# A change to a kernel

A Trainium2 kernel in Tile. Each change is traced through the code before it is run; then its result is given, and at the end why.

## The inputs

From the reference program:

~~~python
D_MODEL = 1024
BATCH = 1
SEQ = 256
DEPTH = 1
RET_HEADS = 4
RET_HEAD_DIM = D_MODEL // 2 // RET_HEADS
RET_WIDTH = RET_HEADS * RET_HEAD_DIM
RET_CHUNK = 128
DN_HEADS = 4
DN_HEAD_DIM = D_MODEL // 2 // DN_HEADS
DN_WIDTH = DN_HEADS * DN_HEAD_DIM
DN_CHUNK = 64
CONV_WIDTH = 4
ROPE_THETA = 10000.0
N_GROUPS = 4
EXPERTS_PER_GROUP = 8
N_EXPERTS = N_GROUPS * EXPERTS_PER_GROUP
TOP_K = 2
D_EXPERT = D_MODEL // 2
N_MOD = 6
NORM_EPS = 1e-6
IN_COLS = 4 * RET_WIDTH + 4 * DN_WIDTH + 2 * DN_HEADS
N_MIXERS = 4
EPS = 1e-6
POOL_WINDOWS = (2, 4, 8, 16)
POOL_GROUP = D_MODEL // len(POOL_WINDOWS)
S5_GROUP = 16
S5_GROUPS = D_MODEL // S5_GROUP
S5_STATE = 64
S5_DT_MIN = 1e-3
S5_DT_MAX = 1e-1
LRU_WIDTH = D_MODEL
LRU_BLOCKS = 4
LRU_BLOCK = LRU_WIDTH // LRU_BLOCKS
LRU_CONV = 4
LRU_C = 8.0
SB_HEADS = 16
SB_HEAD_DIM = D_MODEL // SB_HEADS
SB_Q_BLOCK = 128
FFN_HIDDEN = 2816
FFN_CONV = 3
_drawn_inputs = setup_inputs
def setup_inputs(seed=0):
    out = dict(first_inputs(seed))
    for name, value in second_inputs(seed + 1).items():
        if name != "x":
            out[name + "_2"] = value
    return out
def setup_inputs(seed=0):
    import zlib
    import numpy as np
    out = dict(_drawn_inputs(seed))
    spreads = {}
    factors = {'norm1_w': 3.449,
     'dn_norm_w': 4.595,
     'norm2_w': 3.37,
     'b_group': 23.52,
     'b_expert': 4.678,
     'final_norm_w': 102.77,
     'norm_mix_g_2': 74.585,
     'norm_ffn_g_2': 17.694,
     'pool_b_2': 123.33,
     'ffn_conv_b_2': 34.54}
    for name, (base, spread) in spreads.items():
        noise = np.random.default_rng([zlib.crc32(name.encode()), seed]).standard_normal(out[name].shape)
        drawn = base * np.exp(spread * noise) if base else spread * noise
        out[name] = __import__('jax').numpy.asarray(drawn.astype(out[name].dtype))
    for name, factor in factors.items():
        out[name] = (out[name] * factor).astype(out[name].dtype)
    return out
~~~

## The kernel

This version passes the check below. Parts that the changes do not touch are left out, as marked.

~~~python
import math
from contextlib import ExitStack
import numpy as np
import concourse.bass as bass
import concourse.tile as tile
from concourse import mybir
F32 = mybir.dt.float32
F32R = mybir.dt.float32r
I32 = mybir.dt.int32
U32 = mybir.dt.uint32
AF = mybir.ActivationFunctionType
ALU = mybir.AluOpType
# ... lines 13 to 15 left out
D = 1024
T = 256
NE = 32
SLOTS = 64
DE = 512
FH = 2816
DH = 128
EPS = 1e-6
# ... lines 24 to 30 left out
NSPLIT = 4
# ... lines 32 to 36 left out
NFS = 4
# ... lines 38 to 44 left out
ADA = {'L1': 's4 s5', 'L2': 'e4', 'L3': 's6', 'L4': 'e5', 'L5': 's7 e6', 'E': 'e7', 'F': 's10', 'G': 'e10', 'J': 's11', 'K': 'e11'}
# ... lines 46 to 49 left out
NPOOL = (0, 1)
SCRATCH = 1024
def _consts():
# ... lines 53 to 55 left out
    a["ident"] = np.eye(128, dtype=f)
    a["ones"] = np.ones((128, 128), f)
    a["ustrict"] = (j[:, None] < j[None, :]).astype(f)
    a["iota"] = np.broadcast_to(np.arange(65, dtype=f), (128, 65))
    a["eps"] = np.full((128, 1), EPS, f)
    inv = (f(10000.0) ** (-np.arange(0, DH, 2, dtype=f) / f(DH))).astype(f)
# ... lines 62 to 80 left out
    p_["dec"] = (dec * DH ** -0.5).astype(f).reshape(128, -1)
    band = np.zeros((128, 4, 3, 128))
    for g, w in enumerate(WINDOWS):
        s, t = np.arange(T)[:, None], np.arange(T)[None, :]
        b = ((s <= t) & (s > t - w)) / np.minimum(t + 1, w) - (s == t)
        band[:, g, 0] = b[:128, :128]
        band[:, g, 1] = b[:128, 128:]
        band[:, g, 2] = b[128:, 128:]
    p_["band"] = band.astype(f).reshape(128, -1)
    def pack(d):
        off, cols, n = {}, [], 0
        for k, v in d.items():
            off[k] = (n, n + v.shape[1])
            cols.append(np.ascontiguousarray(v, dtype=f))
            n += v.shape[1]
        return np.ascontiguousarray(np.concatenate(cols, 1)), off
# ... lines 97 to 103 stand in the diff
    SM_OFF[_k] = (_n, _n + _w)
    _n += _w
NSM = _n
def layout(inp):
    f = np.float32
    g = {k: np.asarray(v) for k, v in inp.items()}
    def colT(v):
        return np.ascontiguousarray(v.reshape(-1, 128).T)
    def tiles(w, n):
        k = w.shape[0] // 128
        return np.ascontiguousarray(w.reshape(k, 128, w.shape[1] // n, n).transpose(2, 1, 0, 3))
    def rep(v):
        return np.broadcast_to(np.asarray(v).reshape(1, -1), (128, v.size))
    o = {}
    o["x"] = np.ascontiguousarray(g["x"][0])
    o["pos"] = np.ascontiguousarray(g["positions"][0].reshape(2, 128).T)
    sm = {}
    sm["cT"] = colT(g["c"][0])
    sm["n1T"] = colT(g["norm1_w"][0])
    sm["n2T"] = colT(g["norm2_w"][0])
    sm["badaT"] = colT(g["b_ada"][0])
    sm["convw"] = g["conv_w"][0].T.reshape(12, 128, 4).transpose(1, 0, 2).reshape(128, 48)
    sm["alog"] = rep(np.concatenate([g["a_log"][0]] * 2))
    sm["dt"] = rep(np.concatenate([g["dt_bias"][0]] * 2))
    sm["dnw"] = rep(g["dn_norm_w"][0])
    sm["bge"] = rep(np.concatenate([g["b_group"][0], np.full(4, -NEG, f), g["b_expert"][0]]))
# ... lines 130 to 139 stand in the diff
    ab = np.zeros((D, 32), f)
    ab[:, :8] = w_in[:, 4096:]
    o["wab"] = np.ascontiguousarray(ab.reshape(8, 128, 32).transpose(1, 0, 2))
    wr = np.zeros((D, 64), f)
    wr[:, :4] = g["w_group"][0]
    wr[:, 8:40] = g["w_expert"][0]
    o["wr"] = np.ascontiguousarray(wr.reshape(8, 128, 64).transpose(1, 0, 2))
    o["w_out"] = tiles(g["w_out"][0], 512)
    o["w1"] = np.ascontiguousarray(g["w1"][0].reshape(NE, 8, 128, DE).transpose(0, 2, 1, 3))
    o["w3"] = np.ascontiguousarray(g["w3"][0].reshape(NE, 8, 128, DE).transpose(0, 2, 1, 3))
    o["w2"] = np.ascontiguousarray(g["w2"][0].reshape(NE, 4, 128, D).transpose(0, 2, 1, 3))
    o["pool_w"] = np.ascontiguousarray(g["pool_w_2"][0].reshape(4, 2, 128, 256).transpose(2, 0, 1, 3))
    fw = g["ffn_w_in_2"][0].reshape(8, 128, 2, 11, 256).transpose(3, 1, 0, 2, 4)
    o["ffn_w_in"] = np.ascontiguousarray(fw.reshape(11, 128, 8, 512))
    fo = g["ffn_w_out_2"][0].reshape(22, 128, D).transpose(1, 0, 2)
    o["ffn_w_out"] = np.ascontiguousarray(fo)
    o["ca"], o["cf"], o["cp"], o["cd"] = CA, CF, CP, CD
    return o
def build(ctx, tc, io, out, dbg=None):
    nc = tc.nc
    V, S, G, PE = nc.vector, nc.scalar, nc.gpsimd, nc.tensor
    per = ctx.enter_context(tc.tile_pool(name="per", bufs=1))
    rings = {q: ctx.enter_context(tc.tile_pool(name="ring" + q, bufs=RING_A)) for q in "ef"}
    rings["h"] = ctx.enter_context(tc.tile_pool(name="ringh", bufs=1))
    slots = []
    pp = ctx.enter_context(tc.tile_pool(name="pp", bufs=4, space=PSUM))
    ptag = ["pa"]
    def bank(tag=None):
        return pp.tile([128, 512], F32, name="ps", tag=tag or ptag[0])
    def wload(src, k, n, q=None):
        if q is None:
            q = slots.pop(0)
            slots.append(q)
# ... lines 173 to 176 left out
    def copy(dst, src):
        _alt[0] ^= 1
        if _alt[0]:
            V.tensor_copy(dst, src)
        else:
            S.activation(dst, src, AF.Copy)
    def affine(dst, src, a, b):
# ... lines 184 to 186 left out
        else:
            S.activation(dst, src, AF.Identity, scale=a, bias=b)
    def dump(name, ap):
        if dbg is not None and name in dbg:
            nc.gpsimd.dma_start(dbg[name], ap)
    sm = per.tile([128, NSM], F32, name="sm")
    nc.sync.dma_start(sm, io["small"])
    ca = per.tile([128, CA.shape[1]], F32, name="ca")
    def smv(k):
        a, b = SM_OFF[k]
        return sm[:, a:b]
    def cav(k):
        a, b = CA_OFF[k]
        return ca[:, a:b]
    ident = cav("ident")
    eps = cav("eps")
    x1 = per.tile([128, 2, D], F32, name="x1")
    g2b = per.tile([128, D], F32, name="g2b")
# ... lines 205 to 208 left out
    def rinv(dst, ss, dim):
        S.activation(dst, ss, AF.Sqrt, scale=1.0 / dim, bias=eps)
        V.reciprocal(dst, dst)
    def rsqrt(v, scale, bias):
        V.tensor_scalar(v, v, scale, bias, op0=ALU.mult, op1=ALU.add)
        G.tensor_tensor(v, v, mhalf.to_broadcast(list(v.shape)), op=ALU.pow)
    front = ExitStack()
    fl = front.enter_context(tc.tile_pool(name="frontl", bufs=1, side="right"))
# ... lines 217 to 220 left out
    def ft(shape, name, bufs=None, tag=None, dtype=F32):
        return fp.tile(shape, dtype, name=name, tag=tag or name, **({"bufs": bufs} if bufs else {}))
# ... lines 223 to 226 left out
    def t2(shape, name):
        if ptag[0] == "pa":
            return dp.tile(shape, F32, name=name, tag="t2a", bufs=N2)
        return fp.tile(shape, F32, name=name, tag="t2b", bufs=N2B)
    def split(pool, src, shape, nm, bufs, eng=None, tag=None, heng=None):
        hi = pool.tile(shape, F32R, name=nm + "h", tag=(tag or nm) + "h", bufs=bufs)
        lo = pool.tile(shape, F32R, name=nm + "l", tag=(tag or nm) + "l", bufs=bufs)
        if heng is None:
            S.activation(hi, src, AF.Copy)
        else:
            heng.tensor_copy(hi, src)
        (eng or V).tensor_tensor(lo, src, hi.bitcast(F32), op=ALU.subtract)
        return hi, lo
    def mm3(ps, ah, al, bh, bl, first, last):
        for n, (a, b) in enumerate(((ah, bh), (ah, bl), (al, bh))):
            PE.matmul(ps, lhsT=a, rhs=b, start=first and n == 0, stop=last and n == 2)
# ... lines 243 to 252 left out
    small = {"ca": (ca, io["ca"]), "pos": (pos, io["pos"]), "x": (x1, io["x"].rearrange("(t p) d -> p t d", p=128)),
             "wab": (wab, io["wab"]), "cf": (cf, io["cf"]), "wr": (wr, io["wr"]), "dec": (dect, io["cd"])}
    pairs = [(p, nm, g) for p in range(NE // 2) for nm in ("w1", "w3", "w2") for g in range(2)]
    wt = {}
    def expert_dma(key, room, pieces):
        p, nm, g = key
        k = 4 if nm == "w2" else 8
        wt[key] = room.rearrange("p a n -> p (a n)").rearrange("p (a n) -> p a n", a=k)
        for c in range(0, k, k // pieces):
            nc.sync.dma_start(wt[key][:, c:c + k // pieces], io[nm][2 * p + g][:, c:c + k // pieces])
    def loads(names):
        for i in names.split():
            if i in small:
                nc.sync.dma_start(*small[i])
            elif i[0] == "X":
                room = rings[i[1]].tile([128, 8, 512], F32, name="wt", tag="wt")
                expert_dma(pairs[len(slots)], room, 1)
                slots.append([i[1], room])
            else:
# ... lines 272 to 274 left out
                if part:
                    if n not in d:
                        d[n] = rings[i[-1]].tile([128, 8, 512], F32, name="wt", tag="wt")
                    k = slice(int(part[0]), int(part[1]))
                    nc.sync.dma_start(d[n][:, k], io[src][n][:, k])
                else:
                    d[n] = wload(io[src][n], 8, 512, i[-1])
    loads(LOADS)
    ea = ft([128, 2, 4], "ea")
    S.activation(ea, smv("alog").rearrange("p (t h) -> p t h", t=2), AF.Exp)
    silc = ft([128, 8], "silc")
    S.activation(silc, smv("cT"), AF.Silu)
    srep = fl.tile([128, 8, 32], F32, name="srep")
    G.memset(srep, 0.0)
    V.tensor_copy(srep[:, :, 0], silc)
    mhalf = ft([128, 1], "mhalf")
    G.memset(mhalf, -0.5)
    g1b = fl.tile([128, D], F32, name="g1b")
    modTf = modT.rearrange("p a b -> p (a b)")
    def ada_steps(j, rows, side):
        w = w_ada.pop(j)
        acc = fl.tile([128, 512], F32, name="acc", tag="acc", bufs=NACC)
        if rows:
            G.tensor_tensor(acc.rearrange("p (b c) -> p b c", b=4), ident[:, None, :].to_broadcast([128, 4, 128]),
                            smv("badaT")[:, 4 * j:4 * j + 4, None].to_broadcast([128, 4, 128]), op=ALU.mult)
        if j in ADA_ACT:
            for k in range(8):
                S.activation(w[:, k, :], w[:, k, :], AF.Copy, scale=silc[:, k:k + 1])
                if k % 2:
                    G.tensor_tensor(w[:, k, :], w[:, k, :], w[:, k - 1, :], op=ALU.add)
                    if k > 1:
                        G.tensor_tensor(w[:, k, :] if k < 7 or rows else acc, w[:, k, :], w[:, k - 2, :], op=ALU.add)
                    if k == 7 and rows:
                        G.tensor_tensor(acc, acc, w[:, k, :], op=ALU.add)
                yield
        elif side:
            for k in range(8):
                c = silc[:, k:k + 1]
                if k == 0 and not rows:
# ... lines 314 to 317 left out
        else:
            ps = bank("pa")
            for kk in range(2):
                for q in range(4):
                    PE.matmul(ps[32 * q:32 * q + 32, :], lhsT=srep[:, 2 * q + kk, :], rhs=w[:, 2 * q + kk, :],
# ... lines 323 to 330 left out
    def ada_sum(j, rows=False):
        for _ in ada_steps(j, rows, False):
            pass
    def ada_cols(j):
        acc = sums.pop(j)
        ps = bank("pa")
        if j in SIDE.values():
# ... lines 338 to 340 left out
            col = ps.rearrange("p (b c) -> p b c", c=64)[:, 0:4, 0]
        else:
# ... lines 343 to 345 left out
            col = ps[:, 0:4]
# ... lines 347 to 349 left out
        ps = bank("pa")
        PE.matmul(ps, lhsT=cav("ones"), rhs=acc, start=True, stop=True)
# ... lines 352 to 365 left out
        V.tensor_scalar(n, n, MAGIC, MAGIC, op0=ALU.add, op1=ALU.subtract)
# ... lines 367 to 376 left out
    sr = trig(0.0)
    cr = trig(0.25)
    S.activation(rsn[:, :, 1, :], sr, AF.Sin)
    for hf in range(2):
# ... lines 381 to 407 left out
    for i in range(2):
# ... lines 409 to 414 left out
        hi, lo = hs_[i]
        for k2 in range(2):
            ps = bank().rearrange("p (k t) -> p k t", k=2)
            for k in range(2):
                for t in range(2):
                    kk = 4 * i + 2 * k2 + k
                    PE.transpose(ps[:, k, 128 * t:128 * t + 128], xn[t][:, 128 * kk:128 * kk + 128], ident)
            for k in range(2):
                kk = 4 * i + 2 * k2 + k
# ... lines 424 to 431 left out
        for m in range(4) if KPOOL else ():
            wh, wl = split(fl, w_in[5][:, 4 * i:4 * i + 4, 128 * m:128 * m + 128], [128, 4, 128], "w", NFS,
# ... lines 434 to 436 left out
    def transposed(dst, src, a, b):
        for k2 in range(4):
# ... lines 439 to 442 left out
            for k in range(2):
                kk = 2 * k2 + k
# ... lines 445 to 459 left out
    def conv_silu(w, off, ps=None, first=()):
        first = list(first)
        if ps is None:
            ps = [bank("pb").rearrange("p (i t) -> p i t", i=2) for m in range(2)]
            for m in range(4):
                for k4 in range(2):
                    wh, wl = first.pop(0) if first else next(w)
# ... lines 467 to 476 left out
        for m in range(4):
            c = 4 * (off + m)
            for tap in range(3):
                sh = 3 - tap
# ... lines 481 to 486 left out
        ps = bank().rearrange("p (h c) -> p h c", h=4)
# ... lines 488 to 493 left out
        ps = bank()
# ... lines 495 to 509 left out
    for kk in range(2):
# ... lines 511 to 522 left out
    V.tensor_scalar(beta, beta, 1.0, None, op0=ALU.add)
# ... lines 524 to 530 left out
    V.tensor_scalar(z1, na, 2.0, None, op0=ALU.add)
    V.reciprocal(z1, z1)
    V.tensor_tensor(z1, z1, na, op=ALU.mult)
    z2 = ft([128, 2, 4], "z2")
    V.tensor_tensor(z2, z1, z1, op=ALU.mult)
# ... lines 536 to 539 left out
    V.scalar_tensor_tensor(lnu, lnu, 1.0, z1, op0=ALU.add, op1=ALU.mult)
    V.tensor_scalar(lnu, lnu, 2.0, None, op0=ALU.mult)
    V.scalar_tensor_tensor(xa, xa, 0.0, lnu, op0=ALU.max, op1=ALU.add)
# ... lines 543 to 558 left out
        ps = bank().rearrange("p (h c) -> p h c", h=4)
        PE.matmul(ps, lhsT=cav("ones"), rhs=gm, start=True, stop=True)
# ... lines 561 to 571 left out
    V.tensor_tensor(ak, ak, beta, op=ALU.mult)
# ... lines 573 to 586 left out
        ps = b4()
# ... lines 588 to 592 left out
    ps = to_nat(yk, 0)
# ... lines 594 to 606 left out
        ps = [sixteen() for t in range(2)]
# ... lines 608 to 625 left out
    ps = [bank().rearrange("p (h c) -> p h c", c=32) for t in range(2)]
# ... lines 627 to 635 left out
    ps = [bank().rearrange("p (h c) -> p h c", c=32) for t in range(2)]
# ... lines 637 to 645 left out
    ps = [bank().rearrange("p (h c) -> p h c", c=64) for t in range(2)]
# ... lines 647 to 653 left out
    ps = [bank().rearrange("p (h c) -> p h c", c=64) for t in range(2)]
# ... lines 655 to 659 left out
    ps = [bank().rearrange("p (h c) -> p h c", c=64) for t in range(2)]
# ... lines 661 to 671 left out
    G.tensor_tensor(vk, beta, rk, op=ALU.mult)
    vb = t4([128, 2, 4, DH], "vb")
    for t in range(2):
        ps = to_nat(yv, t)
        V.tensor_tensor(vb[:, t], ps, vk[:, t, :, None].to_broadcast([128, 4, DH]), op=ALU.mult)
    ada("E")
    ps = b4()
# ... lines 679 to 682 left out
    ps = b4()
# ... lines 684 to 689 left out
    ps = b4()
# ... lines 691 to 695 left out
    ps = b4()
# ... lines 697 to 709 left out
        ps = b4()
        for h in range(4):
            PE.matmul(ps[:, h, :], lhsT=ts(yq, h, t), rhs=ts(yk, h, t), start=True, stop=True)
        at = t2([128, 4, 128], "gm")
# ... lines 714 to 720 left out
    ps = b4()
    for h in range(4):
        PE.matmul(ps[:, h, :], lhsT=atT[:, 0, h, :], rhs=u0[:, h, :], start=True, stop=True)
    V.tensor_tensor(dno[:, 0], ps, rq[:, 0, :, None].to_broadcast([128, 4, DH]), op=ALU.mult)
    ps = b4()
# ... lines 726 to 728 left out
    V.tensor_tensor(oi, ps, qe[:, :, None].to_broadcast([128, 4, DH]), op=ALU.mult)
    ps = b4()
    for h in range(4):
        PE.matmul(ps[:, h, :], lhsT=atT[:, 1, h, :], rhs=v1[:, h, :], start=True, stop=True)
    V.tensor_tensor(dno[:, 1], ps, rq[:, 1, :, None].to_broadcast([128, 4, DH]), op=ALU.mult)
# ... lines 734 to 740 left out
    def nat_mm(w, xp, evac, at=None, halfway=None):
        ps = [bank("pb"), bank("pb")]
# ... lines 743 to 745 left out
        for k in range(8):
            if k == 4 and halfway:
                halfway()
            wh, wl = split(fl, w[:, k, :], [128, 512], "w", NFS, G if k in NPOOL else V)
            for t in range(2):
                if t and at == "o1" and k > 7 - NLATE:
                    late.append((k, wh, wl))
                else:
                    mm3(ps[t], xp(0, k, t), xp(1, k, t), wh, wl, k == 0, k == 7)
# ... lines 755 to 757 left out
        for t in range(2):
            for k, wh, wl in late if t else ():
                mm3(ps[t], xp(0, k, t), xp(1, k, t), wh, wl, k == 0, k == 7)
# ... lines 761 to 765 left out
    def rot_proj(j, nm):
        rT = l4([128, 4, T], nm)
        def ev(t, ps):
# ... lines 769 to 771 left out
            for a in range(2):
                V.tensor_tensor(r2[:, :, a, :], pv[:, :, 1 - a, :],
                                rsn[:, t, a, None, :].to_broadcast([128, 4, 64]), op=ALU.mult)
            V.tensor_tensor(r.rearrange("p h a c -> p h (a c)"), ps.rearrange("p (h c) -> p h c", h=4),
                            rcs[:, t].rearrange("p a c -> p (a c)")[:, None, :].to_broadcast([128, 4, 128]), op=ALU.mult)
            V.tensor_tensor(r, r, r2, op=ALU.add)
            p2 = bank("pa").rearrange("p (h c) -> p h c", h=4)
            for h in range(4):
                PE.transpose(p2[:, h, :], r[:, h].rearrange("p a c -> p (a c)"), ident)
            copy(rT[:, :, 128 * t:128 * t + 128], p2)
# ... lines 782 to 789 left out
    proj_nat(2, lambda t, ps: copy(rv[:, t].rearrange("p h c -> p (h c)"), ps))
# ... lines 791 to 793 left out
    for h in range(4):
        ps = bank("pa")
# ... lines 796 to 800 left out
    for t in range(2):
        ps = b4()
# ... lines 803 to 808 left out
        copy(reto[:, t], ps)
    dump("reto", reto)
    def headnorm(o, nm):
        sq = ft([128, 2, 4], nm)
        junk = t2([128, 512], "junk")
        for t in range(2):
            for h in range(4):
                S.activation(junk[:, 128 * h:128 * h + 128], o[:, t, h, :], AF.Square, accum_out=sq[:, t, h:h + 1])
        rsqrt(sq.rearrange("p t h -> p (t h)"), 1.0 / DH, EPS)
        return sq
    def gated(j, o, sq, w):
        def ev(t, ps):
            sg = t2([128, 4, DH], "sg")
            S.activation(sg, ps.rearrange("p (h c) -> p h c", h=4), AF.Silu)
            if w is not None:
                G.tensor_tensor(sg, sg, w[:, None, :].to_broadcast([128, 4, DH]), op=ALU.mult)
            V.tensor_tensor(o[:, t], o[:, t], sq[:, t, :, None].to_broadcast([128, 4, DH]), op=ALU.mult)
# ... lines 826 to 829 left out
    mix.append(gated(7, dno, headnorm(dno, "dsq"), smv("dnw")))
# ... lines 831 to 833 left out
    V.scalar_tensor_tensor(A2, modT[:, 4, :], 1.0, smv("n2T"), op0=ALU.add, op1=ALU.mult)
    B2 = modT[:, 3, :]
    wrB = t2([128, 8, 64], "wrB")
    G.tensor_tensor(wrB, wr, B2[:, :, None].to_broadcast([128, 8, 64]), op=ALU.mult)
    wrA = wr
    G.tensor_tensor(wrA, wr, A2[:, :, None].to_broadcast([128, 8, 64]), op=ALU.mult)
# ... lines 840 to 842 left out
    PE.matmul(psb_[:, :40], lhsT=cav("ones"), rhs=wrs[:, :40], start=True, stop=True)
    rbias = per.tile([128, 40], F32, name="rbias")
    V.tensor_tensor(rbias, psb_[:, :40], smv("bge"), op=ALU.add)
    ptag[0] = "pa"
    mh, ml = [], []
    for i in range(2):
        mh.append(fl.tile([128, 4, T], F32R, name="mh", tag="hh", bufs=2))
        ml.append(fl.tile([128, 4, T], F32R, name="ml", tag="hl", bufs=2))
        for t in range(2):
            ps = b4()
            for h in range(4):
                PE.transpose(ps[:, h, :], mix[i][:, t, 128 * h:128 * h + 128], ident)
            tc_ = slice(128 * t, 128 * t + 128)
            S.activation(mh[i][:, :, tc_], ps, AF.Copy)
            V.tensor_tensor(ml[i][:, :, tc_], ps, mh[i].bitcast(F32)[:, :, tc_], op=ALU.subtract)
# ... lines 858 to 864 left out
    for half in range(2):
        def ev(t, ps):
            tmp = fl.tile([128, 512], F32, name="xo", tag="xo", bufs=1)
            c = slice(512 * half, 512 * half + 512)
            V.tensor_tensor(tmp, ps, g1b[:, c], op=ALU.mult)
            V.tensor_tensor(x1[:, t, c], x1[:, t, c], tmp, op=ALU.add)
            S.activation(ps, x1[:, t, c], AF.Square, accum_out=ss2[:, t, half:half + 1])
            if half:
                logits(half, t)
        def logits(half, t):
            pt = b4()
            for k in range(4):
                PE.transpose(pt[:, k, :], x1[:, t, 512 * half + 128 * k:512 * half + 128 * k + 128], ident)
            xt = fl.tile([128, 4, 128], F32, name="xt", tag="acc", bufs=NACC)
            copy(xt, pt)
            if not half:
                psl.append(bank("pb"))
# ... lines 882 to 884 left out
    dump("x1", x1)
# ... lines 886 to 888 left out
    for (t, c), ps in res.items():
        PE.matmul(ps, lhsT=ident, rhs=x1[:, t, 512 * c:512 * c + 512], start=True, stop=False)
    xg = x1.rearrange("p t d -> p (t d)").rearrange("p (k s) -> p k s", k=8)
    tlws = ExitStack()
    tail_w = {}
    def load_tail():
        ringd.close()
        rings["c"] = ctx.enter_context(tc.tile_pool(name="ringc", bufs=RING_C, reuse_waits="tile"))
        slots[:] = [s for s in slots if s[0] in "efh"] + [["c", None] for i in range(RING_C)]
        tail_w["split"] = ctx.enter_context(tc.tile_pool(name="ffnw", bufs=1, reuse_waits="tile"))
        tlw = tlws.enter_context(tc.tile_pool(name="tailw", bufs=1, reuse_waits="tile"))
        def tw(shape, name):
            return tlw.tile(shape, F32, name=name)
# ... lines 902 to 916 stand in the diff
        return mp.tile(shape, dtype, name=name, tag=tag or name, **({"bufs": bufs} if bufs else {}))
    xh = mt([128, 2, D], "xh", dtype=F32R)
    xl = mt([128, 2, D], "xl", dtype=F32R)
    for t in range(2):
        V.tensor_tensor(ss2[:, t, 0:1], ss2[:, t, 0:1], ss2[:, t, 1:2], op=ALU.add)
    rinv(ss2[:, :, 0], ss2[:, :, 0], D)
    for t in range(2):
        S.activation(xh[:, t, :], x1[:, t, :], AF.Copy, scale=ss2[:, t, 0:1])
    hand = ExitStack()
    hand.enter_context(tc.manual_schedule(engines={ENG.DVE}))
    scratch, used = mt([128, 512], "router", tag="Yl"), [0]
    def sr(shape, name, dtype=F32):
        n = int(np.prod(shape[1:]))
        v = scratch[:, used[0]:used[0] + n]
        used[0] += n
        if dtype != F32:
            v = v.bitcast(dtype)
        return v.rearrange("p (a b) -> p a b", a=shape[1]) if len(shape) > 2 else v
    lg = sr([128, 2, 40], "lg")
# ... lines 936 to 938 left out
    io32 = cav("iota")[:, 0:32]
    mx = sr([128, 2, 8], "mx")
    gi = sr([128, 2, 8], "gi", dtype=U32)
    nmx = sr([128, 2], "nmx")
    pz = sr([128, 2], "pz")
    ge = sr([128, 2, 4], "ge")
# ... lines 945 to 948 left out
    for t in range(2):
        S.activation(ge[:, t, :], lg[:, t, 0:4], AF.Exp, bias=nmx[:, t:t + 1], accum_out=pz[:, t:t + 1])
    ohg = sr([128, 2, 4], "ohg")
    V.tensor_tensor(ohg, cav("iota")[:, None, 0:4].to_broadcast([128, 2, 4]), gi[:, :, 0:1].to_broadcast([128, 2, 4]),
                    op=ALU.not_equal)
    em = sr([128, 2, 32], "em")
    V.scalar_tensor_tensor(em.rearrange("p t (g e) -> p t g e", g=4), ohg[:, :, :, None].to_broadcast([128, 2, 4, 8]), -NEG,
                           lg[:, :, 8:40].rearrange("p t (g e) -> p t g e", g=4), op0=ALU.mult, op1=ALU.add)
    emx = sr([128, 2, 8], "emx")
    ei = sr([128, 2, 8], "ei", dtype=U32)
# ... lines 959 to 961 left out
    enm = sr([128, 2], "enm")
    V.tensor_scalar(enm, emx[:, :, 0], -1.0, None, op0=ALU.mult)
    ee = sr([128, 2, 8], "ee")
    ez = sr([128, 2], "ez")
    for t in range(2):
        S.activation(ee[:, t, :], emx[:, t, :], AF.Exp, bias=enm[:, t:t + 1], accum_out=ez[:, t:t + 1])
    oh = [sr([128, 2, 32], f"oh{i}") for i in range(2)]
    for i in range(2):
        V.tensor_tensor(oh[i], io32[:, None, :].to_broadcast([128, 2, 32]),
                        ei[:, :, i:i + 1].to_broadcast([128, 2, 32]), op=ALU.is_equal)
    M = sr([128, 2, 32], "M")
    V.tensor_tensor(M, oh[0], oh[1], op=ALU.add)
    psk = bank("pa")
    PE.matmul(psk[:, 0:32], lhsT=cav("ustrict"), rhs=M[:, 0, :], start=True, stop=True)
    PE.matmul(psk[:, 32:64], lhsT=cav("ustrict"), rhs=M[:, 1, :], start=True, stop=False)
    PE.matmul(psk[:, 32:64], lhsT=cav("ones"), rhs=M[:, 0, :], start=False, stop=True)
    psn = bank("pa")
    for t in range(2):
        PE.matmul(psn[:, 0:32], lhsT=cav("ones"), rhs=M[:, t, :], start=t == 0, stop=t == 1)
    V.scalar_tensor_tensor(ranks, psk[:, 0:64].rearrange("p (t e) -> p t e", t=2), 1.0, M, op0=ALU.add, op1=ALU.mult)
    def hits(q):
        OH = mt([128, 2, 4, SLOTS], "OH", dtype=F32R)
        V.tensor_tensor(OH, cav("iota")[:, None, None, 1:65].to_broadcast([128, 2, 4, SLOTS]),
                        ranks[:, :, 4 * q:4 * q + 4, None].to_broadcast([128, 2, 4, SLOTS]), op=ALU.is_equal)
        return OH
    OH = hits(0)
    big = sr([128, 1], "bigc")
    V.tensor_reduce(big, psn[:, 0:32], axis=AX.X, op=ALU.max)
    bigi = sr([128, 1], "bigi", dtype=I32)
    V.tensor_copy(bigi, big)
    for t in range(2):
        V.scalar_tensor_tensor(xl[:, t, :], x1[:, t, :], ss2[:, t, 0:1], xh.bitcast(F32)[:, t, :], op0=ALU.mult, op1=ALU.subtract)
    pg = sr([128, 2], "pg")
    V.reciprocal(pg, pz)
    V.reciprocal(ez, ez)
    pe = sr([128, 2, 2], "pe")
    V.tensor_tensor(pe, ee[:, :, 0:2], ez[:, :, None].to_broadcast([128, 2, 2]), op=ALU.mult)
    psum_ = sr([128, 2], "psum_")
    V.tensor_tensor(psum_, pe[:, :, 0], pe[:, :, 1], op=ALU.add)
    V.reciprocal(psum_, psum_)
    V.tensor_tensor(psum_, psum_, pg, op=ALU.mult)
    V.tensor_tensor(pe, pe, psum_[:, :, None].to_broadcast([128, 2, 2]), op=ALU.mult)
    for i in range(2):
        V.tensor_tensor(oh[i], oh[i], pe[:, :, i:i + 1].to_broadcast([128, 2, 32]), op=ALU.mult)
    V.tensor_tensor(gates, oh[0], oh[1], op=ALU.add)
# ... lines 1007 to 1009 left out
    def overflow():
            nmax = nc.values_load(bigi[0:1, 0:1], min_val=0, max_val=T)
            with tc.If(nmax > SLOTS):
                def h2T(k):
                    return xg[:, k, :]
                for k in range(8):
                    ps = bank()
                    for t in range(2):
                        for x in (xh, xl):
                            PE.matmul(ps[:, 128 * t:128 * t + 128], lhsT=x.bitcast(F32)[:, t, 128 * k:128 * k + 128], rhs=ident,
                                      start=x is xh, stop=x is xl)
                    affine(h2T(k), ps[:, :T], A2[:, k:k + 1], B2[:, k:k + 1])
                gov = mt([128, 2, NE], "gov")
                V.tensor_scalar(gov, ranks, float(SLOTS), None, op0=ALU.is_gt)
                V.tensor_tensor(gov, gov, gates, op=ALU.mult)
                with tc.For_i(0, NE, 1) as e:
                    gcol = sr([128, 2], "gcol")
                    V.tensor_copy(gcol, gov[:, :, bass.ds(e, 1)].rearrange("p t o -> p (t o)"))
                    for f in range(4):
# ... lines 1029 to 1035 stand in the diff
                        hs = mt([128, T], "hs", tag="Yh")
                        S.activation(hs, hps[0][:, :T], AF.Silu)
# ... lines 1038 to 1044 stand in the diff
                                PE.matmul(py, lhsT=hs[:, 128 * t:128 * t + 128], rhs=w2b, start=True, stop=True)
                                ty = mt([128, 512], "ty", tag="hidT")
                                V.scalar_tensor_tensor(ty, py, gcol[:, t:t + 1], g2b[:, cs], op0=ALU.mult, op1=ALU.mult)
                                PE.matmul(res[t, c], lhsT=ident, rhs=ty, start=False, stop=False)
                gather(0, OH)
    def gather(q, OH):
        for d4 in range(0, 8, 2 if q else 8):
            dn = range(d4, d4 + (2 if q else 8))
            ps = {d: bank("pa").rearrange("p (d s) -> p d s", d=2) for d in dn[::2]}
            for x in (xh, xl):
                for t, d in [(t, d) for t in range(2) for d in dn] if x is xh else [(t, d) for d in dn for t in range(2)]:
                    PE.matmul(ps[d - d % 2][:, d % 2, :], lhsT=x[:, t, 128 * d:128 * d + 128],
# ... lines 1057 to 1059 left out
    def slot_rows(p, OH):
        pt = bank("pa")
        oh = [OH.bitcast(F32)[:, t, 2 * (p % 2):2 * (p % 2) + 2].rearrange("p g s -> p (g s)") for t in range(2)]
        for t in range(2):
            PE.transpose(pt[:, 128 * t:128 * t + 128], oh[t], ident)
        for t in range(2):
            PE.matmul(pt[:, T:T + 2], lhsT=oh[t], rhs=gates[:, t, 2 * p:2 * p + 2], start=t == 0, stop=t == 1)
        oT = mt([128, T], "oT", bufs=2, dtype=F32R)
        copy(oT, pt[:, :T])
        gs = mt([128, 1], "gs", bufs=2)
# ... lines 1070 to 1074 left out
            for y in Y:
                PE.matmul(res[t, c], lhsT=oT[:, 128 * t:128 * t + 128], rhs=y, start=False, stop=False)
    slots[:] = [[q, None] for q in SLOTS_MOE] + slots
    def slot():
        s = slots.pop(0)
        slots.append(s)
        if s[1] is None:
            s[1] = rings[s[0]].tile([128, 8, 512], F32, name="wt", tag="wt")
        return s[1]
    last = NE // 2 - 1
    order = ExitStack()
    order.enter_context(tc.manual_schedule(engines={ENG.PE, ENG.SP}))
# ... lines 1087 to 1093 stand in the diff
        for nm in ("w1", "w3", "w2"):
            if p == NE // 2 - 1:
                k = 4 if nm == "w2" else 8
                for g in range(2):
                    wt[p, nm, g] = slot().rearrange("p a n -> p (a n)").rearrange("p (a n) -> p a n", a=k)
                for c in range(0, k, k // 4):
                    for g in range(2):
                        nc.sync.dma_start(wt[p, nm, g][:, c:c + k // 4], io[nm][2 * p + g][:, c:c + k // 4])
                continue
            for g in range(2):
                if (p, nm, g) not in wt:
                    expert_dma((p, nm, g), slot(), PIECES if pairs.index((p, nm, g)) in FINE else 1)
        if p == NE // 2 - 1:
            nc.sync.dma_start(tail_w["pw"], io["pool_w"])
            nc.sync.dma_start(tail_w["cp"], io["cp"])
        ph = []
        for nm in ("w1", "w3"):
            ps = bank("pa")
            for k in range(8):
                for g in range(2):
# ... lines 1114 to 1125 stand in the diff
        hidT = mt([128, 4, 128], "hidT")
        copy(hidT, ps)
        if p % 2 and p < last:
            OH = hits(p // 2 + 1)
            gather(p // 2 + 1, OH)
        if p < last:
            nxt = slot_rows(p + 1, OH)
        py = [bank("pa"), bank("pa")]
        for i in range(8):
            c, f = (i % 2, i // 2) if p == NE // 2 - 1 else (i // 4, i % 4)
            for g in range(2):
                PE.matmul(py[c][64 * g:64 * g + 64, :], lhsT=hidT[:, f, 64 * g:64 * g + 64],
                          rhs=wt[p, "w2", g][:, f, 512 * c:512 * c + 512], start=f == 0, stop=f == 3)
        Y = []
        for c in range(2):
            g2c = g2b[:, 512 * c:512 * c + 512]
            if p == last:
                Y.append(mt([128, 512], "Yf", tag="Yh" if c == 0 else "Yl"))
# ... lines 1144 to 1146 left out
            yh, yl = (mt([128, 512], "Y" + i, dtype=F32R) for i in "hl")
            S.activation(yh, py[c], AF.Copy)
            V.tensor_tensor(yl, py[c], yh.bitcast(F32), op=ALU.subtract)
# ... lines 1150 to 1154 left out
    S.activation(sqw, hid[:, 0:1], AF.Square)
    S.activation(sqw, sqw, AF.Sqrt)
    moe.close()
    slots[:] = [q for q, t in slots]
    tl = ctx.enter_context(tc.tile_pool(name="tail", bufs=1, side="right", reuse_waits="tile"))
    def tt(shape, name, bufs=None, tag=None, dtype=F32):
        return tl.tile(shape, dtype, name=name, tag=tag or name, **({"bufs": bufs} if bufs else {}))
    cp, pw, fwb, pbb = (tail_w[k] for k in ("cp", "pw", "fwb", "pbb"))
    band = cp.rearrange("p (g b c) -> p g b c", g=4, b=3)
    ffng = smv("ffngT")
    junk = tt([128, 512], "junk")
    sq = [tail_w["split"].tile([128, 512], F32R, name="sq", tag="wh", bufs=NSPLIT) for i in range(4)]
    s3 = tt([128, 2, 2], "s3")
    s4 = tt([128, 2, 2], "s4")
    s5 = tt([128, 2, 2], "s5")
# ... lines 1170 to 1177 stand in the diff
        S.activation(sq[2 * t], res[t, c], AF.Square, accum_out=s3[:, t, c:c + 1])
        V.tensor_tensor(v3[:, t, cs], res[t, c], fwb[:, cs], op=ALU.mult)
# ... lines 1180 to 1187 stand in the diff
        else:
            S.activation(sq[1], v3[:, t, cs], AF.Square, accum_out=s4[:, t, c:c + 1])
        if c:
            r3, r4 = s3[:, t, 0:1], s4[:, t, 0:1]
            V.tensor_tensor(r3, r3, s3[:, t, 1:2], op=ALU.add)
            V.scalar_tensor_tensor(r4, r3, EPS, r4, op0=ALU.mult, op1=ALU.add)
            V.tensor_scalar(r4, r4, 1.0 / D, EPS * EPS, op0=ALU.mult, op1=ALU.add)
            S.activation(s4[:, t, 1:2], s4[:, t, 1:2], AF.Sqrt, scale=1.0 / D, bias=r4)
            V.reciprocal(s4[:, t, 1:2], s4[:, t, 1:2])
            rinv(r3, r3, D)
    for t in range(2):
        for c in range(2):
            PE.matmul(res[t, c], lhsT=oT.bitcast(F32)[:, 128 * t:128 * t + 128], rhs=Y[c], start=False, stop=True)
            stats(t, c)
    ps4 = [[bank("pb") for hf in range(2)] for t in range(2)]
    zs = tt([128, 2, D], "zs")
    for t in range(2):
        tc_ = slice(128 * t, 128 * t + 128)
        for hf in range(2):
            ps = bank("pa")
            for k in range(4):
                dd = 4 * hf + k
# ... lines 1210 to 1223 stand in the diff
            for g in (2 * hf, 2 * hf + 1):
                for s_ in range(t + 1):
                    PE.matmul(ps[:, 256 * (g % 2):256 * (g % 2) + 256], lhsT=band[:, g, t + s_, :],
# ... lines 1227 to 1264 stand in the diff
    ptag[0] = "pa"
# ... lines 1266 to 1290 stand in the diff
        for f in range(n):
            fi = 4 * q + f
            hh, hl = hid_parts.pop(fi)
            wh, wl = split(tail_w["split"], w[:, f, :], [128, D], "w", NSPLIT, G)
            for t in range(2):
                tc_ = slice(128 * t, 128 * t + 128)
                for c in range(2):
                    cc = slice(512 * c, 512 * c + 512)
                    mm3(po[t][c], hh[:, tc_], hl[:, tc_], wh[:, cc], wl[:, cc], fi == 0, fi == 21)
    for j in range(11):
        up(j)
        if j >= 2 and j % 2 == 0:
            down(j // 2 - 1)
    down(5)
    for t in range(2):
        for c in range(2):
            xs = x1[:, t, 512 * c:512 * c + 512]
# ... lines 1308 to 1310 left out
def kernel(**inputs):
# ... lines 1312 to 1315 left out
    io = {k[3:]: nc.dram_tensor(k, a.shape, mybir.dt.from_np(a.dtype), kind="ExternalInput").ap() for k, a in arrays.items()}
    out = nc.dram_tensor("out_0", (T, D), F32, kind="ExternalOutput").ap()
    with tile.TileContext(nc) as tc, ExitStack() as ctx:
        build(ctx, tc, io, out)
    r = run_bass_kernel_spmd(nc, [arrays], core_ids=[0])
    return r.results[0]["out_0"].reshape(1, T, D)
~~~

## The check

Each version is built for the chip and then run in the instruction-level simulator with its race detector on. The run must end, and the outputs must be finite and agree with the reference within bounds. A version can fail by a data race, a semaphore race, a deadlock, NaN or inf, wrong values, a read of memory that it has not written, or a refusal by the build. The simulator fills memory that was never written with NaN and refuses most reads of bytes that still belong to an earlier tile. Tile gives a tile its slot at its first write; tiles of one tag take their slots in the order in which the code first writes them, while other ready work may be reordered; a deadlock over slots is found when the kernel is built. The race detector takes semaphore waits and drains, with what follows from them, as order. Queue order serves between TensorE's matmuls and transposes, except in the row-tile case below; on another engine it does not order a compute instruction's write after an earlier compute instruction's read, whatever the distance. It also counts as data races, when nothing orders them, two engines on one PSUM bank and 32-partition quadrant, reads included; two matmuls from different row tiles of one tiling mode into one bank and quadrant; and two Pool instructions in which different Q7 cores both read or both write the same 16 partitions, the cores being counted from each operand's start partition. A wait on an engine's compute instruction covers its earlier compute instructions. Most reads of SBUF or PSUM bytes last written under another tensor's name are refused, padding included.

## Change 1, to the kernel above

~~~diff
--- before.py
+++ after.py
@@ -97,7 +97,7 @@
     return pack(a), pack(f_), p_["band"], p_["dec"]
 (CA, CA_OFF), (CF, CF_OFF), CP, CD = _consts()
 SMALL = [("cT", 8), ("n1T", 8), ("n2T", 8), ("badaT", 48), ("convw", 48), ("alog", 8), ("dt", 8), ("dnw", 128),
-         ("bge", 40), ("fnT", 8), ("mixgT", 8), ("ffngT", 8), ("fconvw", 132), ("fconvb", 44)]
+         ("bge", 40), ("fnT", 8), ("mixgT", 8), ("ffngT", 8), ("pbT", 8), ("psT", 8), ("fconvw", 132), ("fconvb", 44)]
 SM_OFF = {}
 _n = 0
 for _k, _w in SMALL:
@@ -130,10 +130,11 @@
     sm["fnT"] = colT(g["final_norm_w"])
     sm["mixgT"] = colT(g["norm_mix_g_2"][0])
     sm["ffngT"] = colT(g["norm_ffn_g_2"][0])
+    sm["pbT"] = colT(g["pool_b_2"][0])
+    sm["psT"] = colT(g["pool_scale_2"][0])
     sm["fconvw"] = g["ffn_conv_w_2"][0].T.reshape(44, 128, 3).transpose(1, 0, 2).reshape(128, 132)
     sm["fconvb"] = colT(g["ffn_conv_b_2"][0])
     o["small"] = np.ascontiguousarray(np.concatenate([sm[k] for k, _ in SMALL], 1).astype(f, copy=False))
-    o["rows"] = np.ascontiguousarray(np.stack([g["final_norm_w"], g["pool_b_2"][0], g["pool_scale_2"][0]]).reshape(1, -1))
     o["w_ada"] = tiles(g["w_ada"][0], 512)
     w_in = g["w_in"][0]
     o["w_in"] = tiles(np.ascontiguousarray(w_in[:, :4096]), 512)
@@ -902,15 +903,19 @@
         cp = tw([128, CP.shape[1]], "cp")
         pw = tw([128, 4, 2, 256], "pw")
         rows = tw([128, 3, D], "rows")
-        rf = rows.rearrange("p i d -> p (i d)")
-        nc.sync.dma_start(rf[0:1, :], io["rows"])
-        V.tensor_tensor(rows[0:1, 1, :], rows[0:1, 1, :], rows[0:1, 2, :], op=ALU.mult)
-        for i in range(6):
-            ps = bank("pa")
-            PE.matmul(ps, lhsT=cav("ones")[0:1, :], rhs=rf[0:1, 512 * i:512 * i + 512], start=True, stop=True)
-            copy(rf[:, 512 * i:512 * i + 512], ps)
         fwb, psb = rows[:, 0, :], rows[:, 2, :]
-        tail_w.update(cp=cp, pw=pw, fwb=fwb, pbb=rows[:, 1, :], psb=psb)
+        tail_w.update(cp=cp, pw=pw, rows=rows, fwb=fwb, pbb=rows[:, 1, :], psb=psb, pool=tlw)
+    def tail_rows():
+        bp = tail_w["pool"].tile([128, 8], F32, name="bp", tag="bp")
+        V.tensor_tensor(bp, smv("pbT"), smv("psT"), op=ALU.mult)
+        for i, col in enumerate((smv("fnT"), bp, smv("psT"))):
+            for hf in range(2):
+                dg = tail_w["pool"].tile([128, 4, 128], F32, name="dg", tag="dg", bufs=2)
+                G.tensor_tensor(dg, ident[:, None, :].to_broadcast([128, 4, 128]),
+                                col[:, 4 * hf:4 * hf + 4, None].to_broadcast([128, 4, 128]), op=ALU.mult)
+                ps = bank("pa")
+                PE.matmul(ps, lhsT=cav("ones"), rhs=dg.rearrange("p b c -> p (b c)"), start=True, stop=True)
+                copy(tail_w["rows"][:, i, 512 * hf:512 * hf + 512], ps)
     moe = ExitStack()
     mp = moe.enter_context(tc.tile_pool(name="moe", bufs=1, side="right", reuse_waits="tile"))
     def mt(shape, name, bufs=None, tag=None, dtype=F32):
@@ -1029,7 +1034,7 @@
                         hps = [bank(), bank()]
                         for i, nm in enumerate(("w1", "w3")):
                             for k4 in range(0, 8, 4):
-                                wb = mt([128, 4, 128], "wb", tag="hid")
+                                wb = mt([128, 4, 128], "wb", tag="Yl")
                                 nc.sync.dma_start(wb, io[nm][bass.ds(e, 1), :, k4:k4 + 4, 128 * f:128 * f + 128].rearrange("o p k n -> (o p) k n"))
                                 for k in range(k4, k4 + 4):
                                     PE.matmul(hps[i][:, :T], lhsT=wb[:, k - k4, :], rhs=h2T(k), start=k == 0, stop=k == 7)
@@ -1038,7 +1043,7 @@
                         V.tensor_tensor(hs, hs, hps[1][:, :T], op=ALU.mult)
                         for c in range(2):
                             cs = slice(512 * c, 512 * c + 512)
-                            w2b = mt([128, 512], "wb", tag="hid")
+                            w2b = mt([128, 512], "wb", tag="Yl")
                             nc.sync.dma_start(w2b, io["w2"][bass.ds(e, 1), :, f, cs].rearrange("o p n -> (o p) n"))
                             for t in range(2):
                                 py = bank()
@@ -1087,7 +1092,6 @@
     for key in pairs[8:11]:
         expert_dma(key, slot(), 1)
     gather(0, OH)
-    overflow()
     for p in range(NE // 2):
         if p == 12:
             load_tail()
@@ -1114,12 +1118,17 @@
                     PE.matmul(ps[64 * g:64 * g + 64, :], lhsT=xg[:, k, 128 * (p % 2) + 64 * g:128 * (p % 2) + 64 * g + 64], rhs=wt[p, nm, g][:, k, :],
                               start=k == 0, stop=k == 7)
             ph.append(ps)
+            if nm == "w1":
+                hid = mt([128, DE], "hid")
+                S.activation(hid, ps, AF.Silu)
+                if not p:
+                    overflow()
         oT, gs = slot_rows(0, OH) if not p else nxt
-        hid = mt([128, DE], "hid")
-        S.activation(hid, ph[0], AF.Silu)
         V.scalar_tensor_tensor(hid, ph[1], gs, hid, op0=ALU.mult, op1=ALU.mult)
         if p:
             scatter(*prev, 1)
+        if p == 13:
+            tail_rows()
         ps = b4()
         for f in range(4):
             PE.transpose(ps[:, f, :], hid[:, 128 * f:128 * f + 128], ident)
@@ -1170,8 +1179,6 @@
     v3 = tt([128, 2, D], "v3")
     xT = tt([128, 8, T], "dT")
     mf, psb = smv("mixgT"), tail_w["psb"]
-    for g in range(4):
-        G.tensor_tensor(pw[:, g], pw[:, g], psb[:, None, 256 * g:256 * g + 256].to_broadcast([128, 2, 256]), op=ALU.mult)
     def stats(t, c):
         cs = slice(512 * c, 512 * c + 512)
         tc_ = slice(128 * t, 128 * t + 128)
@@ -1180,8 +1187,12 @@
         ps = bank("pa").rearrange("p (h c) -> p h c", h=4)
         for d in range(4):
             PE.transpose(ps[:, d, :], v3[:, t, 512 * c + 128 * d:512 * c + 128 * d + 128], ident)
-        V.tensor_tensor(xT[:, 4 * c:4 * c + 4, tc_], ps, mf[:, 4 * c:4 * c + 4, None].to_broadcast([128, 4, 128]),
-                        op=ALU.mult)
+        if t:
+            for d in range(4):
+                S.activation(xT[:, 4 * c + d, tc_], ps[:, d, :], AF.Copy, scale=mf[:, 4 * c + d:4 * c + d + 1])
+        else:
+            V.tensor_tensor(xT[:, 4 * c:4 * c + 4, tc_], ps, mf[:, 4 * c:4 * c + 4, None].to_broadcast([128, 4, 128]),
+                            op=ALU.mult)
         if c and t:
             V.scalar_tensor_tensor(sq[3], v3[:, t, cs], 1.0, v3[:, t, cs], op0=ALU.mult, op1=ALU.mult,
                                    accum_out=s4[:, t, c:c + 1])
@@ -1210,14 +1221,15 @@
                 PE.matmul(ps[:, 256 * (k // 2):256 * (k // 2) + 256], lhsT=xT[:, dd, tc_], rhs=pw[:, dd // 2, dd % 2, :],
                           start=k % 2 == 0, stop=k % 2 == 1)
             cs = slice(512 * hf, 512 * hf + 512)
-            if hf:
-                V.tensor_scalar(zs[:, t, cs], ps, s4[:, t, 1:2], None, op0=ALU.mult)
-            else:
-                S.activation(zs[:, t, cs], ps, AF.Copy, scale=s4[:, t, 1:2])
+            V.scalar_tensor_tensor(zs[:, t, cs], ps, s4[:, t, 1:2], psb[:, cs], op0=ALU.mult, op1=ALU.mult)
     for t in range(2):
         V.scalar_tensor_tensor(x1[:, t, :], v3[:, t, :], s3[:, t, 0:1], pbb, op0=ALU.mult, op1=ALU.add)
     pre = []
     w0 = wload(io["ffn_w_in"][0], 8, 512)
+    def pre_split(i, vg):
+        c = 256 * vg + 128 * i
+        pre.append(split(tail_w["split"], w0[:, :, c:c + 128], [128, 8, 128], "w", NSPLIT))
+    pre_split(0, 0)
     for t in range(2):
         for hf in range(2):
             ps = ps4[t][hf]
@@ -1227,38 +1239,43 @@
                               rhs=zs[:, s_, 256 * g:256 * g + 256], start=s_ == 0, stop=s_ == t)
             cs = slice(512 * hf, 512 * hf + 512)
             V.tensor_tensor(x1[:, t, cs], x1[:, t, cs], ps, op=ALU.add)
-            S.activation(junk, x1[:, t, cs], AF.Square, accum_out=s5[:, t, hf:hf + 1])
-        r5 = s5[:, t, 1:2]
-        V.tensor_scalar(s5[:, t, 0:1], s5[:, t, 0:1], 1.0 / D, EPS, op0=ALU.mult, op1=ALU.add)
-        S.activation(r5, r5, AF.Sqrt, scale=1.0 / D, bias=s5[:, t, 0:1])
-        V.reciprocal(r5, r5)
-        for hf in range(2):
-            cs = slice(512 * hf, 512 * hf + 512)
-            V.tensor_scalar(v3[:, t, cs], x1[:, t, cs], r5, None, op0=ALU.mult)
     dump("x4", x1)
-    for i in range(2):
-        for vg in range(2):
-            c = 256 * vg + 128 * i
-            pre.append(split(tail_w["split"], w0[:, :, c:c + 128], [128, 8, 128], "w", NSPLIT))
-    gh, gl = [], []
     tlws.close()
     ffp = ExitStack()
     ff = ffp.enter_context(tc.tile_pool(name="ffn", bufs=1, side="right", reuse_waits="tile"))
-    for k2 in range(4):
-        ps = bank("pa").rearrange("p (k t) -> p k t", k=2)
+    def rows_T(x, hi, lo):
+        for k2 in range(4):
+            ps = bank("pa").rearrange("p (k t) -> p k t", k=2)
+            for t in range(2):
+                for k in range(2):
+                    PE.transpose(ps[:, k, 128 * t:128 * t + 128], x[:, t, 128 * (2 * k2 + k):128 * (2 * k2 + k) + 128], ident)
+            for k in range(2):
+                kk = 2 * k2 + k
+                S.activation(hi[:, kk, :], ps[:, k, :], AF.Copy, scale=ffng[:, kk:kk + 1])
+            for k in range(2):
+                kk = 2 * k2 + k
+                V.scalar_tensor_tensor(lo[:, kk, :], ps[:, k, :], ffng[:, kk:kk + 1], hi.bitcast(F32)[:, kk, :],
+                                       op0=ALU.mult, op1=ALU.subtract)
+    gh, gl = (ff.tile([128, 8, T], F32R, name="g" + c, tag="g" + c) for c in "hl")
+    gh0, gl0 = tt([128, 8, T], "gh0", tag="dT", dtype=F32R), tt([128, 8, T], "gl0", tag="zs", dtype=F32R)
+    rows_T(x1, gh0, gl0)
+    for i, vg in ((0, 1), (1, 0), (1, 1)):
+        pre_split(i, vg)
+    r5 = ff.tile([128, T], F32, name="r5", tag="r5")
+    def norm_row():
+        psr = bank("pa")
         for t in range(2):
-            for k in range(2):
-                PE.transpose(ps[:, k, 128 * t:128 * t + 128], v3[:, t, 128 * (2 * k2 + k):128 * (2 * k2 + k) + 128], ident)
-        h = ff.tile([128, 2, T], F32R, name="gh", tag="gh", bufs=4)
-        l = ff.tile([128, 2, T], F32R, name="gl", tag="gl", bufs=4)
-        for k in range(2):
-            g = ffng[:, 2 * k2 + k:2 * k2 + k + 1]
-            S.activation(h[:, k, :], ps[:, k, :], AF.Copy, scale=g)
-        for k in range(2):
-            g = ffng[:, 2 * k2 + k:2 * k2 + k + 1]
-            V.scalar_tensor_tensor(l[:, k, :], ps[:, k, :], g, h.bitcast(F32)[:, k, :], op0=ALU.mult, op1=ALU.subtract)
-            gh.append(h[:, k, :])
-            gl.append(l[:, k, :])
+            for hf in range(2):
+                S.activation(junk, x1[:, t, 512 * hf:512 * hf + 512], AF.Square, accum_out=s5[:, t, hf:hf + 1])
+            r = s5[:, t, 1:2]
+            V.tensor_scalar(s5[:, t, 0:1], s5[:, t, 0:1], 1.0 / D, EPS, op0=ALU.mult, op1=ALU.add)
+            S.activation(r, r, AF.Sqrt, scale=1.0 / D, bias=s5[:, t, 0:1])
+            V.reciprocal(r, r)
+            dg = ff.tile([128, 128], F32, name="dg", tag="dg", bufs=2)
+            V.tensor_scalar(dg, ident, r, None, op0=ALU.mult)
+            PE.matmul(psr[:, 128 * t:128 * t + 128], lhsT=cav("ones"), rhs=dg, start=True, stop=True)
+            V.tensor_scalar(v3[:, t], x1[:, t], r, None, op0=ALU.mult)
+        S.activation(r5, psr[:, :T], AF.Copy)
     cw, cb = smv("fconvw"), smv("fconvb")
     ptag[0] = "pb"
     po = [[bank() for c in range(2)] for t in range(2)]
@@ -1266,25 +1283,38 @@
     hid_parts = {}
     def up(j):
         w = wload(io["ffn_w_in"][j], 8, 512) if j else None
-        for i in range(2):
-            ys = []
-            for vg in range(2):
-                m = 22 * vg + 2 * j + i
-                c = 256 * vg + 128 * i
-                wh, wl = split(tail_w["split"], w[:, :, c:c + 128], [128, 8, 128], "w", NSPLIT) if j else pre.pop(0)
-                ps = bank()
-                for k in range(8):
-                    mm3(ps[:, :T], wh[:, k, :], wl[:, k, :], gh[k], gl[k], k == 0, k == 7)
-                y = ff.tile([128, T], F32, name="yf", tag="yf", bufs=4)
-                S.activation(y, ps[:, :T], AF.Identity, scale=cw[:, 3 * m + 2:3 * m + 3], bias=cb[:, m:m + 1])
-                for tap in range(2):
-                    sh = 2 - tap
-                    V.scalar_tensor_tensor(y[:, sh:], ps[:, :T - sh], cw[:, 3 * m + tap:3 * m + tap + 1], y[:, sh:],
-                                           op0=ALU.mult, op1=ALU.add)
-                ys.append(y)
-            S.activation(ys[1], ys[1], AF.Silu)
-            G.tensor_tensor(ys[0], ys[0], ys[1], op=ALU.mult)
-            hid_parts[2 * j + i] = split(ff, ys[0], [128, T], "hf", 8)
+        def product(i, vg):
+            c = 256 * vg + 128 * i
+            wh, wl = split(tail_w["split"], w[:, :, c:c + 128], [128, 8, 128], "w", NSPLIT) if j else pre.pop(0)
+            ps = bank()
+            for k in range(8):
+                h, l = (gh, gl) if j else (gh0, gl0)
+                mm3(ps[:, :T], wh[:, k, :], wl[:, k, :], h[:, k, :], l[:, k, :], k == 0, k == 7)
+            return ps
+        tiles = [(i, vg) for i in range(2) for vg in range(2)]
+        ahead = [product(*m) for m in tiles[:0 if j else 2]]
+        if not j:
+            norm_row()
+        ys = []
+        for i, vg in tiles:
+            m = 22 * vg + 2 * j + i
+            ps = ahead.pop(0) if ahead else product(i, vg)
+            if not j:
+                V.tensor_tensor(ps[:, :T], ps[:, :T], r5, op=ALU.mult)
+            y = ff.tile([128, T], F32, name="yf", tag="yf", bufs=4)
+            S.activation(y, ps[:, :T], AF.Identity, scale=cw[:, 3 * m + 2:3 * m + 3], bias=cb[:, m:m + 1])
+            for tap in range(2):
+                sh = 2 - tap
+                V.scalar_tensor_tensor(y[:, sh:], ps[:, :T - sh], cw[:, 3 * m + tap:3 * m + tap + 1], y[:, sh:],
+                                       op0=ALU.mult, op1=ALU.add)
+            ys.append(y)
+            if j + vg == 0 and i:
+                rows_T(v3, gh, gl)
+            if vg:
+                S.activation(ys[1], ys[1], AF.Silu)
+                G.tensor_tensor(ys[0], ys[0], ys[1], op=ALU.mult)
+                hid_parts[2 * j + i] = split(ff, ys[0], [128, T], "hf", 8)
+                ys = []
     def down(q):
         n = min(4, 22 - 4 * q)
         w = wload(io["ffn_w_out"][:, 4 * q:4 * q + n, :], n, D)
~~~

### Trace

1. The hunks, in order.
 - `SMALL`/`layout`: adds `pbT` and `psT` (8 columns each) and removes `o["rows"]`.
 - `load_tail`: the row DMA and broadcast go. New `tail_rows` uses `bp` and `dg` (bufs 2) in `tailw`, and six "pa" banks.
 - `overflow`: `wb` and `w2b` move from tag "hid" to tag "Yl" in pool `moe`.
 - Expert loop: `overflow()` moves from before p=0 to inside p=0, after the w1 product and the Silu into `hid`. `tail_rows()` is called at p=13.
 - Tail: `pw` is no longer scaled by `psb`. The scale moves to the `zs` evacuation. `stats` uses S for t=1.
 - FFN: `rows_T`, `gh0`/`gl0` on tags "dT"/"zs", `norm_row`, `r5`, and a new `up` with `product`.

2. `SMALL` and `layout`. Both new names are 8 wide, and `colT` of a 1024-vector gives 128x8. `NSM` grows by 16 columns, 64 bytes per partition. `layout` concatenates in `SMALL` order, so the offsets agree. The only printed reader of `io["rows"]` is removed.

3. `tail_rows`. Does it fill all of `rows` before a read? i runs 0..2 and hf 0..1, each writing 512 columns: i=0, hf=0 writes `rows[:,0,0:512]`, and i=2, hf=1 writes `rows[:,2,512:1024]`. All 3072 columns are written under the name `rows`. ones times the diagonal gives `col[c]` at column 128b+c on every partition. Row 1 is `bp` = b*s, which matches the old product. The first reader is `stats` through `fwb`, after the loop. The Pool operands `ident`, `col` and `dg` are in SBUF, which is legal. The room left for `tailw` beside the other pools cannot be formed from the printed lines.

4. `overflow` placement. At p=0, does the w3 product read a damaged `xg`? The overflow body writes `h2T(k)` over `xg[:, k, :]` and ends with `gather(0, OH)`, which rewrites it, so w3 would see the gathered rows. The w1 result is already in `hid` by `S.activation(hid, ps, AF.Silu)`, and its bank is not read later, since only `ph[1]` is. `hid` is now live across the body, which explains why `wb` left tag "hid".

5. Tag "Yl" during `overflow`. Who holds it? The pool is `tc.tile_pool(name="moe", bufs=1, ...)`, and `mt` passes `bufs` only when given. The calls `mt([128, 4, 128], "wb", tag="Yl")` and `mt([128, 512], "wb", tag="Yl")` give none, so there is one slot of 2048 bytes. The earlier holder is `scratch, used = mt([128, 512], "router", tag="Yl"), [0]`. Its slices include `bigi`, `pg`, `pe` and `M`.

6. Is `scratch` finished before the first `wb` write? `values_load(bigi[0:1, 0:1])` reads it just before the If, which alone would be ordered ahead. Inside the For, however, `gcol = sr([128, 2], "gcol")` takes a further slice of the same tile. By a count of the printed `sr` calls: 80+16+16+2+2+8 = 124, ohg 8 and em 64 give 196, emx and ei give 228, enm, ee and ez give 248, oh gives 376, M gives 440, and the rest gives 450. `gcol` then sits near columns 450..451 of `scratch`, still inside the 512. `sr` allocates nothing new.

7. The first trip by hand (f=0).
 - `V.tensor_copy(gcol, ...)` writes `scratch`.
 - i=0, k4=0: the DMA into `wb` is the first write of a second "Yl" tile and needs the only slot.
 - The slot is freed when every accessor of `scratch` is done. One accessor is `V.scalar_tensor_tensor(ty, py, gcol[:, t:t + 1], ...)`.
 - That instruction reads `py`, which comes from a matmul of `hs` and `w2b`.
 - `hs` comes from `hps[0]` and `hps[1]`, whose matmuls take `wb` as lhsT.
 - So the `wb` DMA waits for the `scratch` release, which waits for the `ty` instruction, which waits for `wb`. The circle closes in one trip.

8. Could a line break the circle? A separate `gcol` tile would, but `sr` returns `scratch[:, used[0]:used[0] + n]`. A second buffer would, but none is given. A branch not taken at run time does not help, because slots are assigned when the kernel is built and the If body is scheduled in full. In the version before, `wb` took tag "hid", whose first real tile came after `overflow()`, while `hs` took "Yh" and `ty` took "hidT", neither holding `scratch`. The old form had no such circle. Lines 1007 to 1009 are left out, but they cannot change what `sr` returns in the printed `gcol` line unless they rebind a name.

9. A cross-check on "Yl": `yl` at the end of p=0 also takes it, after `overflow`, and `gates` is read up to the last `slot_rows`. `gates` therefore lives elsewhere, and `scratch` was meant to die before p=0's `yl`. Only `gcol` keeps it alive inside `overflow`.

10. Tail evacuation. `pw` scaled by `psb` per output column equals `ps * s4 * psb[:, cs]` afterwards. The operands are one PSUM tensor, a [P,1] scalar and one SBUF tensor, so a single tensor input is in PSUM. `zs` is written in full before the band matmuls. In `stats`, scaling by `mf` column 4c+d on S matches the broadcast form.

11. FFN front. `gh0` needs the "dT" slot, and `xT` was last read by the pool matmuls. `gl0` needs "zs", last read by the band matmuls. Both are 8*256 = 2*1024 words. The four `split` pairs match NSPLIT=4: `pre` is appended in the order (0,0), (0,1), (1,0), (1,1), and `tiles` pops in that order. The two products ahead take "pa" banks 1 and 2, and `psr` takes bank 3. The Vector reads of `ps` and `r5` follow, and the banks cycle as they are drained.

12. `norm_row` algebra. ones times diag(r) gives r over tokens on all partitions, so `ps * r5` equals the product with normalised rows, and the conv bias is added afterwards. `v3` is written there and read by `rows_T(v3, gh, gl)` at i=1, vg=0, before j=1 uses `gh`. The write `V.tensor_scalar(v3[:, t], ...)` follows the last reads of the old `v3` in the `x1` update. No fault shows here.

13. Weighing. The tail and FFN changes trace clean on the printed lines. The finding of step 7 depends on neither schedule nor data: one "Yl" slot is wanted by `wb` while `gcol`, a slice of the earlier "Yl" tile, must still be read downstream of `wb`. It is met when the kernel is built, before anything runs. The forecast is a deadlock over slots.

Verdict before the run: it deadlocks (chance of passing: 4 in 100).

### Result

The version deadlocked.

~~~text
DeadlockException: Deadlock detected!
Tile wb_2533 (needed by I-2534, InstDMACopy from kernel.py::1038) is waiting for a slot of tag 'Yl' of pool 'moe' (bufs=1); all of that tag's slots are held by router_2334.
If the tiles on a line above must be live at the same time, raise bufs= for their tag or give some of them another tag.
  line 1348, in kernel: with tile.TileContext(nc) as tc, ExitStack() as ctx:
~~~

## Trying a fix

Steps 5 to 8 found this fault: `wb_2533`, whose write is I-2534, is the first "Yl" tile of `overflow`, and `router_2334` is `scratch`, kept alive by `gcol` in the one slot. The repair gives the weight buffers a tag with no live holder; "Yh" is one once `hs` moves to "oT".

~~~diff
--- before.py
+++ after.py
@@ -1035,14 +1035,14 @@
                         for i, nm in enumerate(("w1", "w3")):
                             for k4 in range(0, 8, 4):
-                                wb = mt([128, 4, 128], "wb", tag="Yl")
+                                wb = mt([128, 4, 128], "wb", tag="Yh")
                                 nc.sync.dma_start(wb, io[nm][bass.ds(e, 1), :, k4:k4 + 4, 128 * f:128 * f + 128].rearrange("o p k n -> (o p) k n"))
                                 for k in range(k4, k4 + 4):
                                     PE.matmul(hps[i][:, :T], lhsT=wb[:, k - k4, :], rhs=h2T(k), start=k == 0, stop=k == 7)
-                        hs = mt([128, T], "hs", tag="Yh")
+                        hs = mt([128, T], "hs", tag="oT", bufs=2)
                         S.activation(hs, hps[0][:, :T], AF.Silu)
                         V.tensor_tensor(hs, hs, hps[1][:, :T], op=ALU.mult)
                         for c in range(2):
                             cs = slice(512 * c, 512 * c + 512)
-                            w2b = mt([128, 512], "wb", tag="Yl")
+                            w2b = mt([128, 512], "wb", tag="Yh")
                             nc.sync.dma_start(w2b, io["w2"][bass.ds(e, 1), :, f, cs].rearrange("o p n -> (o p) n"))
                             for t in range(2):
~~~

"Yh" and "oT" have no printed holder until after `overflow()` in p=0, so no buffer in the body waits for `scratch`. `wb` and `w2b` fill the 2048 bytes of "Yh"; `hs` fits the 1024 bytes of each "oT" slot, so neither tag grows. Each weight tile is consumed before the next is written. The main risk is a second fault that the build stop hid, in the moved branch or the FFN front. Chance of passing: 77 in 100.

The patched version passed the check.

The pass confirms that the build no longer stops over "Yl" and that no other fault appeared in the check; it does not show whether the overflow branch was taken, and the patched version was not run on a chip. The patch cures the fault: `wb` and `w2b` now wait for no tile that needs them. It gives up only the change's choice of "Yl" for them. A separate `gcol` tile, as in step 8, is another place to mend.

## Why change 1 failed

The rule is that a tag's slot passes on only after the last access to the tile that holds it, and that a slice counts as an access to its whole tile. It follows from a tile's release depending on all of its accessors. Slots are assigned while the kernel is built, so a circle of such waits is met there. Before the change these lines were protected because `wb` took tag "hid", whose Silu tile was first written after `overflow()`, so `scratch` could stay alive through the loop.

On a chip. The build stops while the instructions are being ordered, so no program exists and nothing reaches a chip.

The trace in hindsight. Step 7 decided it, with steps 5, 6 and 8 in support. The printed `sr` calls do add up to 450 columns, though left-out lines may add more. Step 9 is false in "Only `gcol` keeps it alive inside `overflow`": `overflow` also reads `bigi`, a `scratch` slice, through `values_load`. That read comes before the If, so `gcol` is the only printed use after `wb`. Its statement that `gates` lives elsewhere is an inference, since its declaration is left out. Step 1 is loose in counting six "pa" banks for `tail_rows`: they are six tiles in turn on the tag's four slots. The patched version keeps the tail and FFN code of steps 10 to 12, and for the simulator its pass bears out that no fault shows there. It also shows that `tailw`, whose room step 3 left open, fits.

To carry over. When a tile is moved to a tag whose slots older tiles may still hold, list every access to those tiles, also through slices cut by helpers such as `sr`. Check that a slot can come free without an instruction that depends on the new tile.
